# A change to a kernel

A Trainium2 kernel in raw Bass. Each change is traced through the code before it is run; then its result is given, and at the end why.

## The inputs

From the reference program:

~~~python
D_MODEL = 1024
BATCH = 1
SEQ = 512
DEPTH = 1
N_MEM = 256
D_MIX = D_MODEL
D_HYENA = D_MIX // 2
HYENA_GROUPS = 8
HYENA_ORDER = 2
D_MLSTM = D_MIX - D_HYENA
MLSTM_HEADS = 4
MLSTM_HEAD_DIM = D_MLSTM // MLSTM_HEADS
MLSTM_CHUNK = 64
FILTER_BANDS = 16
FILTER_EMB = 1 + 2 * FILTER_BANDS
FILTER_HIDDEN = 64
FILTER_DIRS = 2
FILTER_CH = HYENA_ORDER * FILTER_DIRS * D_HYENA
FILTER_OUT_SCALE = 0.05
DECAY_TARGET = 1e-2
SHORT_DECAY_PCT = 0.3
LONG_DECAY_PCT = 1.5
XATTN_HEADS = 4
XATTN_HEAD_DIM = D_MODEL // XATTN_HEADS
D_FF = 4 * D_MODEL
EPS = 1e-6
HY_COLS = (HYENA_ORDER + 1) * D_HYENA
ML_QK_COLS = 2 * D_MLSTM
ML_GATE_COLS = 4 * MLSTM_HEADS
D_IN_PROJ = HY_COLS + ML_QK_COLS + 2 * D_MLSTM + ML_GATE_COLS
CHUNK = 64
CONV_WIDTH = D_MODEL
CONV_GROUPS = 16
CONV_K = 3
LRU_WIDTH = D_MODEL
LRU_HEADS = 16
LRU_HEAD_DIM = LRU_WIDTH // LRU_HEADS
LRU_CONV_K = 4
LRU_C = 8.0
D_FF_2 = ((-(-8 * D_MODEL // 3)) + 255) // 256 * 256
RMS_EPS = 1e-6
def setup_inputs(seed=0):
    out = dict(first_inputs(seed))
    for name, value in second_inputs(seed + 1).items():
        if name != "x":
            out[name + "_2"] = value
    return out
def setup_inputs(seed=0):
    import zlib
    import numpy as np
    out = dict(_drawn_inputs(seed))
    spreads = {}
    factors = {'hy_filt_freq1': 8.0,
     'hy_filt_freq2': 8.0,
     'hy_norm_g': 4.124,
     'ml_conv_b': 4.245,
     'ml_norm_g': 3.862,
     'norm_x_g': 8.0,
     'norm_mem_g': 8.0,
     'norm_ff_g': 2.793,
     'lru_ba_2': 24.096,
     'lru_bx_2': 8.0,
     'gate_bias_2': 8.0,
     'ln2_g_2': 4.804}
    for name, (base, spread) in spreads.items():
        noise = np.random.default_rng([zlib.crc32(name.encode()), seed]).standard_normal(out[name].shape)
        drawn = base * np.exp(spread * noise) if base else spread * noise
        out[name] = jnp.asarray(drawn.astype(out[name].dtype))
    for name, factor in factors.items():
        out[name] = (out[name] * factor).astype(out[name].dtype)
    return out
~~~

## The kernel

This version passes the check below. Parts that the changes do not touch are left out, as marked.

~~~python
import math
from contextlib import ExitStack
import numpy as np
import concourse.bass as bass
from concourse import mybir
F32 = mybir.dt.float32
F32R = mybir.dt.float32r
ALU = mybir.AluOpType
ACT = mybir.ActivationFunctionType
AX = mybir.AxisListType
P = 128
T = 512
TT = T // P
D = 1024
KT = D // P
MEM = 256
# ... lines 17 to 30 stand in the diff
S_FF = S_XO + N_SQ
S_IN = S_FF + N_FF
S_MG = S_IN + N_IN
S_WO2 = S_MG + N_MG
# ... lines 35 to 44 stand in the diff
E_FF = E_XO + N_SQ
E_IN = E_FF + N_FF
E_MG = E_IN + N_IN
# ... lines 48 to 55 stand in the diff
           ("hy_g", 4), ("ml_g", 4), ("fb1", 1), ("fr1", 1), ("fb2", 1), ("fr2", 1), ("not0", 4))
COL = {}
_n = 0
# ... lines 59 to 68 stand in the diff
    def add(self, ins):
        ins.then_inc(self.sem, 1)
        self.n += 1
    def sync(self):
        self.eng.wait_ge(self.sem, self.off + self.n)
    def loop(self, times, per):
        return _ChainLoop(self, times, per)
class _ChainLoop:
    def __init__(self, chain, times, per):
        self.chain, self.times, self.per = chain, times, per
# ... lines 79 to 91 left out
def build(nc, A, out):
    ctx = ExitStack()
    with ctx:
        def at(name, cols, offset, dt=F32):
            return nc.alloc_sbuf_tensor_at("m_" + name, [P, cols], dt, offset=SBUF0 + offset)
# ... lines 97 to 104 stand in the diff
        YH = at("YH", KT * T, 160 * KB, F32R)
        YL = at("YL", KT * T, 176 * KB, F32R)
# ... lines 107 to 109 left out
        w3 = at("w3", 4 * T, 80 * KB)
        decay = at("decay", TT * T, 88 * KB)
# ... lines 112 to 138 stand in the diff
        K = at("K", KT * MEM, 48 * KB)
        V = at("V", 2 * D, 56 * KB)
        Q = at("Q", KT * T, 136 * KB)
        PR = at("PR", 2 * TT * MEM, 112 * KB)
        PT = at("PT", 2 * T, 120 * KB)
# ... lines 144 to 152 left out
        pA = at("pA", T + 2, 167 * KB)
        t2 = [at(f"t2_{i}", T, (170 + 2 * i) * KB) for i in range(11)]
# ... lines 155 to 169 stand in the diff
            return const[:, bass.ds(k + COL[name], 1)]
        ps = ctx.enter_context(nc.psum_tensor("ps", [P, 8, T], F32))
        def tile(buf, k):
            return buf[:, k * T:(k + 1) * T]
# ... lines 174 to 176 left out
        def dtile(buf, k):
            return buf[:, bass.ds(k * T, T)]
        def f(ap):
            return ap.bitcast(F32)
        landed = [sem(f"landed{i}") for i in range(RING)]
        hi_ready = sem("hi_ready")
        lo_ready = sem("lo_ready")
        pe_done = sem("pe_done")
        evac = sem("evac")
# ... lines 186 to 189 left out
        ld_skip = sem("ld_skip")
        ld_sel = sem("ld_sel")
        ld_mem = sem("ld_mem")
        dchain = sem("dchain")
# ... lines 194 to 204 left out
        norm_rstd = sem("norm_rstd")
# ... lines 206 to 213 stand in the diff
        g_rows = sem("g_rows")
        g_em = sem("g_em")
        g_cols = sem("g_cols")
        g_colsv = sem("g_colsv")
        m_qk = sem("m_qk")
        m_row = sem("m_row")
        m_arg = sem("m_arg")
        m_exp = sem("m_exp")
# ... lines 222 to 229 stand in the diff
        y_back = sem("y_back")
        mixed = sem("mixed")
        z_ready = sem("z_ready")
# ... lines 233 to 260 left out
        sp_exp = sem("sp_exp")
# ... lines 262 to 267 stand in the diff
            def load(n, slot):
                sp.dma_start(raw[:, slot * STRIP:(slot + 1) * STRIP], A["strips"][n]).then_inc(landed[slot], 16)
            for n in range(RING):
                load(n, n)
# ... lines 272 to 284 stand in the diff
                sp.dma_start(out[k], tile(h, k)).then_inc(stored, 16)
            sp.wait_ge(stored, 16 * KT)
        @block.gpsimd
        def _(pool):
            def low(slot):
                c = slice(slot * STRIP, (slot + 1) * STRIP)
                nc.gpsimd.tensor_tensor(w_lo[:, c], raw[:, c], f(w_hi[:, c]), ALU.subtract).then_inc(lo_ready, 1)
            full, rest = divmod(N_STRIPS, RING)
            with pool.Fori(0, full) as i:
                for u in range(RING):
                    pool.wait_ge(hi_ready, i * RING + u + 1)
                    low(u)
            for u in range(rest):
                pool.wait_ge(hi_ready, full * RING + u + 1)
                low(u)
        @block.tensor
        def _(pe):
            def three(dst, slot, k, xh, xl, first, last):
                c = slice(slot * STRIP + k * P, slot * STRIP + (k + 1) * P)
                pe.matmul(dst, w_hi[:, c], xh, start=first, stop=False)
                pe.matmul(dst, w_hi[:, c], xl, start=False, stop=False)
                return pe.matmul(dst, w_lo[:, c], xh, start=False, stop=last)
            def strip(n, slot, bank, xh, xl, kt=KT, taken=None, needs=None, counts=None, width=T):
                pe.wait_ge(lo_ready, n + 1)
                if taken is not None:
                    pe.wait_ge(evac, taken)
                if needs is not None:
                    pe.wait_ge(*needs)
                for k in range(kt):
                    if counts is not None:
                        pe.wait_ge(counts[0], counts[1] + (k + 1))
                    mm = three(ps[:, bank, 0:width], slot, k, xh[:, k * width:(k + 1) * width],
                               xl[:, k * width:(k + 1) * width], k == 0, k == kt - 1)
                mm.then_inc(pe_done, 1)
# ... lines 319 to 331 left out
            for tt in range(TT):
                for u in range(4):
# ... lines 334 to 340 left out
                    for mt in range(2):
                        for k in range(KT):
# ... lines 343 to 347 left out
                            mm = pe.matmul(dst, NL[:, a], w_hi[:, c], start=False, stop=(k == KT - 1))
# ... lines 349 to 353 left out
                for g in range(4):
                    mm = pe.matmul(ps[:, 4 + g, :], hid[0:64, tt * P:(tt + 1) * P],
                                   w3[0:64, g * T:(g + 1) * T], start=True, stop=True)
                mm.then_inc(f_tap, 1)
            pe.wait_ge(evac, E_SPEC)
            pe.wait_ge(f_pair, 2 * TT)
            for s in range(N_SPEC):
                n = S_SPEC + s
                pe.wait_ge(lo_ready, n + 1)
                if s >= 2:
                    pe.wait_ge(evac, E_SPEC + s - 1)
                for part in range(2 if s < 4 else 1):
                    for o in range(2):
                        for k in range(TT):
# ... lines 368 to 444 stand in the diff
                    if q >= 2:
                        pe.wait_ge(mixed, count0 + q - 1)
                    for tt in range(TT):
# ... lines 448 to 460 stand in the diff
                        for part in range(2):
                            for k in range(TT):
                                mm = three(ps[:, (j % 2) * 2 + part, :], n % RING, part * TT + k,
                                           tile(ZH, k), tile(ZL, k), k == 0, k == TT - 1)
                    else:
# ... lines 466 to 470 left out
                        for tt in range(TT):
                            for part in range(2):
                                b = (j % 2) * 2 + part
                                mm = three(ps[:, 4 + tt, :], n % RING, part * TT + tt, tile(QH, b), tile(QL, b),
                                           j == 0 and part == 0, j == 3 and part == 1)
                    mm.then_inc(pe_done, 1)
# ... lines 477 to 528 left out
            with pe.Fori(0, 4) as i:
                for v in range(2):
                    for u in range(6):
# ... lines 532 to 540 left out
                        for g in range(2):
                            mm = three(ps[:, 4 + g, :], s, g, uH[:], uL[:], True, True)
# ... lines 543 to 550 left out
            for size in FFN_CHUNKS:
# ... lines 552 to 556 left out
                with pe.Fori(0, 2) as i:
                    for u in range(4):
                        strip(i * 4 + (s + u), (s + u) % RING, u, FH, FL, kt=size, taken=i * 4 + (e + u - 3),
                              counts=(hidden, 32 + done) if u == 0 else None)
                s, e, done = s + 8, e + 8, done + size
# ... lines 562 to 580 stand in the diff
            def squares(first, times):
                with act.Fori(0, times) as i:
                    for u in range(4):
                        ahead_in(i, 4, first + u)
            act.dma_start(feat[:], A["feat"]).then_inc(ld_filt, 16)
            act.dma_start(const[:], A["const"]).then_inc(ld_filt, 16)
            act.dma_start(memf[:], A["mem"]).then_inc(ld_mem, 16)
            act.dma_start(w3[0:64, :], A["w3"]).then_inc(ld_filt, 16)
            act.dma_start(decay[:], A["decay"]).then_inc(ld_filt, 16)
# ... lines 590 to 599 left out
            for k in range(KT):
                act.dma_start(tile(x_in, k), A["x"][k]).then_inc(ld_x, 16)
            for s in range(N_SPEC):
                ahead(S_SPEC + s)
                act.wait_ge(pe_done, S_SPEC + s + 1)
                for part in range(2 if s < 4 else 1):
                    for o in range(2):
                        dst = HB[:, o * T:(o + 1) * T] if s == 4 else tile((Hc, Hs)[part], o * TT + s)
                        ins = act.activation(dst, ps[:, (s % 2) * 4 + part * 2 + o, :], ACT.Copy)
                        if o == 1 and (part == 1 or s == 4):
                            ins.then_inc(evac, 1)
# ... lines 611 to 652 stand in the diff
            act.wait_ge(mixed, 8)
            act.dma_start(h[:].rearrange("p (k t) -> p k t", k=KT), A["x"].rearrange("k p t -> p k t")
# ... lines 655 to 658 left out
            def exps(hd):
# ... lines 660 to 663 left out
                for tt in range(TT):
                    c = b * TT * MEM + tt * MEM
                    act.activation(PR[:, c:c + MEM], ps[:, b * 6 + tt // 2, (tt % 2) * MEM:(tt % 2 + 1) * MEM],
                                   ACT.Exp, bias=misc[:, b * 16 + 4 + tt:b * 16 + 5 + tt], scale=1.0 / 16,
                                   accum_out=misc[:, b * 16 + 8 + tt:b * 16 + 9 + tt]).then_inc(s_exp, 1)
# ... lines 669 to 725 left out
        def _(dve):
# ... lines 727 to 814 left out
            for tt in range(TT):
                for u in range(4):
                    n = tt * 4 + u
                    dve.wait_ge(pe_done, n + 1)
                    if n < 8:
                        dst, src = K[:, n * MEM:(n + 1) * MEM], ps[:, u, 0:MEM]
                    else:
                        dst = V[:].rearrange("p (a d) -> p a d", a=2)[:, :, (n - 8) * P:(n - 7) * P]
                        src = ps[:, u, 0:MEM].rearrange("p (a d) -> p a d", a=2)
                    dve.tensor_copy(dst, src).then_inc(evac, 1)
# ... lines 825 to 832 left out
            dve.sem_inc(norm_sum, 1)
# ... lines 834 to 862 stand in the diff
                q = slice(32 * d, 32 * d + 4)
                ch.add(dve.tensor_tensor(gF[g, d * T:(d + 1) * T], ps[q, 0, :], rstd[q, :], ALU.mult))
                q = slice(64 + 32 * d, 68 + 32 * d)
                ins = dve.tensor_tensor(gA[g, d * T:(d + 1) * T], ps[q, 0, :], rstd[q, :], ALU.mult)
                if d:
                    ins.then_inc(evac, 1)
                else:
# ... lines 870 to 882 stand in the diff
            def rows(buf, d):
# ... lines 884 to 890 left out
            for d in range(2):
                ch.add(dve.tensor_tensor_scan(rows(gE, d), rows(gA, d), rows(gA, d), 0.0, ALU.max, ALU.max))
            ch.sync()
# ... lines 894 to 975 stand in the diff
                    ch.add(ins)
            ins.then_inc(y_ready, 1)
# ... lines 978 to 994 stand in the diff
                for q, (kind, j) in enumerate(HY_ORDER):
                    if kind == "I":
                        continue
                    dve.wait_ge(pe_done, S_HY + o * N_HY + q + 1)
# ... lines 999 to 1003 left out
                    dve.tensor_tensor(tb, zs, tile(HB, o) if j == 0 else hc, ALU.mult).then_inc(evac, 1)
                    ch.sync()
                    dve.wait_ge(evac, E_HY + o * TT + j + 1)
# ... lines 1007 to 1330 left out
    inv = [[blk(inv_c, j, t) for t in range(TT)] + [blk(inv_s, j, t) for t in range(TT)] for j in range(TT)]
# ... lines 1332 to 1337 left out
    arg = (bands * w).astype(np.float32).astype(np.float64)
# ... lines 1339 to 1343 left out
def kernel(**inputs):
# ... lines 1345 to 1349 left out
    def strips(w, kt=8):
        k, n = w.shape
        s = w.reshape(k // P, P, n // P, P).transpose(2, 1, 0, 3).reshape(n // P, P, k)
        if k < STRIP:
            s = np.concatenate([s, np.zeros((n // P, P, STRIP - k), w.dtype)], axis=2)
        return s
    w_in = x["w_in"]
    gates = np.zeros((D, P), np.float32)
# ... lines 1358 to 1364 stand in the diff
    b_a, c_a, x_a, x_b, g_b, ga, gb = [strips(x["w_in_2"][:, i * D:(i + 1) * D]) for i in range(7)]
# ... lines 1366 to 1376 left out
    at = 0
# ... lines 1378 to 1383 left out
    const = np.zeros((P, NCOL + 4 * P), np.float32)
# ... lines 1385 to 1392 left out
    for i in range(3):
# ... lines 1394 to 1400 stand in the diff
    put("gbb", x["gate_bias_2"][1])
# ... lines 1402 to 1416 left out
    sel = np.zeros((4, 4, P), np.float32)
    for i in range(4):
        sel[i, i] = 1.0
# ... lines 1420 to 1435 left out
~~~

## The check

Each version is built for the chip and then run in the instruction-level simulator with its race detector on. The run must end, and the outputs must be finite and agree with the reference within bounds. A version can fail by a data race, a semaphore race, a deadlock, NaN or inf, wrong values, a read of memory that it has not written, or a refusal by the build. The simulator fills memory that was never written with NaN and refuses most reads of bytes that still belong to an earlier tile. The race detector takes semaphore waits and drains, with what follows from them, as order. Queue order serves between TensorE's matmuls and transposes, except in the row-tile case below; on another engine it does not order a compute instruction's write after an earlier compute instruction's read, whatever the distance. It also counts as data races, when nothing orders them, two engines on one PSUM bank and 32-partition quadrant, reads included; two matmuls from different row tiles of one tiling mode into one bank and quadrant; and two Pool instructions in which different Q7 cores both read or both write the same 16 partitions, the cores being counted from each operand's start partition. A wait on an engine's compute instruction covers its earlier compute instructions. Most reads of SBUF or PSUM bytes last written under another tensor's name are refused, padding included.

## Change 1, to the kernel above

~~~diff
--- before.py
+++ after.py
@@ -17,14 +17,15 @@
 EPS = 1e-6
 RING = 4
 STRIP = 8 * P
-N_SPEC, N_TM, N_QK, N_GATE, N_HY = 5, 20, 8, 1, 8
+N_SPEC, N_VO, N_QK, N_GATE, N_Z, N_HY = 5, 8, 8, 1, 12, 8
 N_KV, N_SQ, N_FF, N_IN, N_MG, N_FFN = 16, 8, 64, 48, 32, 68
 S_KV = 0
 S_SPEC = S_KV + N_KV
-S_TM = S_SPEC + N_SPEC
-S_QK = S_TM + N_TM
+S_VO = S_SPEC + N_SPEC
+S_QK = S_VO + N_VO
 S_GATE = S_QK + N_QK
-S_HY = S_GATE + N_GATE
+S_Z = S_GATE + N_GATE
+S_HY = S_Z + N_Z
 S_WOUT = S_HY + 2 * N_HY
 S_WQ = S_WOUT + N_SQ
 S_XO = S_WQ + N_SQ
@@ -35,10 +36,11 @@
 S_FFN = S_WO2 + N_SQ
 N_STRIPS = S_FFN + N_FFN
 E_SPEC = N_KV
-E_TM = E_SPEC + N_SPEC
-E_QK = E_TM + N_TM
+E_VO = E_SPEC + N_SPEC
+E_QK = E_VO + N_VO
 E_GATE = E_QK + N_QK
-E_HY = E_GATE + N_GATE
+E_Z = E_GATE + N_GATE
+E_HY = E_Z + N_Z
 E_WOUT = E_HY + 8
 E_WQ = E_WOUT + N_SQ
 E_XO = E_WQ + N_SQ
@@ -48,8 +50,11 @@
 E_WO2 = E_MG + N_MG
 E_FFN = E_WO2 + N_SQ
 HY_ORDER = [("F", 0), ("F", 1), ("I", 0), ("F", 2), ("I", 1), ("F", 3), ("I", 2), ("I", 3)]
+STEPS = 4 * 2 * TT
+BLOCKS = N_Z * KT
+BLOCKS_FIRST = 3 * KT
 FFN_CHUNKS = (8, 8, 6)
-COLUMNS = (("mix_g", 8), ("tc0", 20), ("tc1", 20), ("tc2", 20), ("tcb", 20), ("qc0", 8), ("qc1", 8), ("qc2", 8),
+COLUMNS = (("mix_g", 8), ("tc0", 12), ("tc1", 12), ("tc2", 12), ("tcb", 12), ("qc0", 8), ("qc1", 8), ("qc2", 8),
            ("qcb", 8), ("gate_b", 4), ("x_g", 8), ("mem_g", 8), ("ff_g", 8), ("fin_g", 8), ("ln1_g", 8),
            ("ca0", 8), ("ca1", 8), ("ca2", 8), ("cb0", 8), ("cb1", 8), ("cb2", 8), ("cb3", 8), ("cbb", 8),
            ("ba", 8), ("bx", 8), ("lam", 8), ("gba", 8), ("gbb", 8), ("ln2_g", 8), ("fin2_g", 8),
@@ -59,10 +64,14 @@
 for _name, _w in COLUMNS:
     COL[_name] = _n
     _n += _w
-NCOL = 384
+NCOL = 304
 assert _n <= NCOL
 KB = 1024
 SBUF0 = 16512
+def blocks_after(step):
+    return BLOCKS_FIRST + (BLOCKS - BLOCKS_FIRST) * (step + 1) // STEPS
+def first_step(blocks):
+    return next(n for n in range(STEPS) if blocks_after(n) >= blocks)
 class Chain:
     def __init__(self, eng, sem):
         self.eng, self.sem, self.n, self.off = eng, sem, 0, 0
@@ -97,8 +106,8 @@
         def sem(name):
             return ctx.enter_context(nc.semaphore(name))
         raw = at("raw", RING * STRIP, 0)
+        w_lo = at("w_lo", RING * STRIP, 0, F32R)
         w_hi = at("w_hi", RING * STRIP, 16 * KB, F32R)
-        w_lo = at("w_lo", RING * STRIP, 32 * KB, F32R)
         h = at("h", KT * T, 96 * KB)
         XH = at("XH", KT * T, 64 * KB, F32R)
         XL = at("XL", KT * T, 80 * KB, F32R)
@@ -112,27 +121,29 @@
         feat = at("feat", T + 2 * 64, 176 * KB)
         hid = at("hid", T, 179 * KB)
         red = at("red", T, 181 * KB)
-        Hc = at("Hc", 2 * TT * T, 152 * KB)
-        Hs = at("Hs", 2 * TT * T, 168 * KB)
-        HB = at("HB", 2 * T, 184 * KB)
-        TM = at("TM", 20 * T, 96 * KB)
-        QK = at("QK", 8 * T, 136 * KB)
-        cbuf = at("cbuf", 2 * T, 188 * KB)
-        pbuf = at("pbuf", T + 3, 192 * KB + 3584)
-        W = at("W", 8 * T, 64 * KB)
-        gF = at("gF", 2 * T, 80 * KB)
-        gA = at("gA", 2 * T, 84 * KB)
-        gM = at("gM", 2 * T, 88 * KB)
-        gE = at("gE", 2 * T, 92 * KB)
-        gX = at("gX", 2 * T, 64 * KB)
-        gY = at("gY", 2 * T, 68 * KB)
+        Hc = at("Hc", 2 * TT * T, 152 * KB + 128)
+        Hs = at("Hs", 2 * TT * T, 168 * KB + 128)
+        HB = at("HB", 2 * T, 184 * KB + 128)
+        TM = at("TM", 16 * T, 96 * KB)
+        VX = at("VX", 4 * TT * (P + 1), 128 * KB)
+        QK = at("QK", 8 * T, 136 * KB + 128)
+        cbuf = at("cbuf", 2 * T, 188 * KB + 128)
+        czA = at("czA", T, 46 * KB)
+        pbuf = at("pbuf", T + 2, 192 * KB + 5632)
+        W = at("W", 2 * 10 * P, 32 * KB)
+        gM = at("gM", 2 * T, 42 * KB)
+        gF = at("gF", 2 * T, 32 * KB)
+        gA = at("gA", 2 * T, 36 * KB)
+        gE = at("gE", 2 * T, 108 * KB)
+        gX = at("gX", 2 * T, 112 * KB)
+        gY = at("gY", 2 * T, 116 * KB)
         sel = at("sel", 4 * P, 192 * KB + 3584)
         ZH = at("ZH", TT * T, 136 * KB, F32R)
         ZL = at("ZL", TT * T, 144 * KB, F32R)
         QH = at("QH", 4 * T, 120 * KB, F32R)
         QL = at("QL", 4 * T, 128 * KB, F32R)
         skip = at("skip", 2 * T, 192 * KB + 3584)
-        ftmp = at("ftmp", 2 * T, 188 * KB)
+        ftmp = at("ftmp", 2 * T, 188 * KB + 128)
         memf = at("memf", KT * MEM, 152 * KB)
         NH = at("NH", KT * MEM, 160 * KB, F32R)
         NL = at("NL", KT * MEM, 168 * KB, F32R)
@@ -155,15 +166,16 @@
         e0 = at("e0", T, 192 * KB + 3584)
         e1 = at("e1", T, 192 * KB + 5632)
         small = 192 * KB
-        const = at("const", NCOL + 4 * P, small)
+        const = at("const", NCOL + 4 * P, small + 256)
+        sums = at("sums", 16, small + 256 + (NCOL + 4 * P) * 4)
         ident = const[:, NCOL:NCOL + P]
         ones = const[:, NCOL + P:NCOL + 2 * P]
         tri = [const[:, NCOL + 2 * P:NCOL + 3 * P], const[:, NCOL + 3 * P:NCOL + 4 * P]]
-        rstd = at("rstd", T, small + 7680)
-        s0 = at("s0", T, small + 9728)
-        s1 = at("s1", T, small + 11776)
-        acc = at("acc", T, small + 13824)
-        misc = at("misc", 88, small + 15872)
+        rstd = at("rstd", T, small + 7712)
+        s0 = at("s0", T, small + 9760)
+        s1 = at("s1", T, small + 11808)
+        acc = at("acc", T, small + 13856)
+        misc = at("misc", 80, small + 15904)
         def col(name, k=0, rows=P):
             return const[0:rows, COL[name] + k:COL[name] + k + 1]
         def dcol(name, k):
@@ -206,8 +218,11 @@
         x_ready = sem("x_ready")
         conv = sem("conv")
         t_done = sem("t_done")
-        tm_free = sem("tm_free")
+        vo_kept = sem("vo_kept")
         qk_free = sem("qk_free")
+        z_conv = sem("z_conv")
+        z_turned = sem("z_turned")
+        z_kept = sem("z_kept")
         g_abs = sem("g_abs")
         g_exp = sem("g_exp")
         g_ln = sem("g_ln")
@@ -222,8 +237,6 @@
         m_w = sem("m_w")
         m_out = sem("m_out")
         m_outused = sem("m_outused")
-        m_sig = sem("m_sig")
-        m_head = sem("m_head")
         n_inv = sem("n_inv")
         n_root = sem("n_root")
         y_ready = sem("y_ready")
@@ -262,6 +275,12 @@
         def causal(n):
             d, j = n // TT % 2, n % TT
             return slice(0, (j + 1) * P) if d else slice(j * P, T)
+        def weights(n, tt=None):
+            d, j, r = n // TT % 2, n % TT, causal(n)
+            at0 = P * (10 + j * (j + 1) // 2) if d else P * (TT * j - j * (j - 1) // 2)
+            if tt is None:
+                return W[:, at0:at0 + r.stop - r.start]
+            return W[:, at0 + tt * P - r.start:at0 + (tt + 1) * P - r.start]
         block = ctx.enter_context(nc.Block())
         @block.sync
         def _(sp):
@@ -272,13 +291,13 @@
             full, rest = divmod(N_STRIPS - RING, RING)
             with sp.Fori(0, full) as i:
                 for u in range(RING):
-                    sp.wait_ge(lo_ready, i * RING + u + 1)
+                    sp.wait_ge(pe_done, i * RING + u + 1)
                     sp.dma_start(raw[:, u * STRIP:(u + 1) * STRIP],
                                  A["strips"][bass.ds(i * RING + (RING + u), 1)].rearrange("a p c -> (a p) c")
                                  ).then_inc(landed[u], 16)
             for u in range(rest):
                 n = RING + full * RING + u
-                sp.wait_ge(lo_ready, n - RING + 1)
+                sp.wait_ge(pe_done, n - RING + 1)
                 load(n, u)
             for k in range(KT):
                 sp.wait_ge(y_final, k + 1)
@@ -368,77 +387,94 @@
                             mm = three(ps[:, (s % 2) * 4 + part * 2 + o, :], n % RING, part * TT + k,
                                        tap(part, 0, o * TT + k), tap(part, 1, o * TT + k), k == 0, k == TT - 1)
                 mm.then_inc(pe_done, 1)
-            pe.wait_ge(evac, E_TM)
+            pe.wait_ge(evac, E_VO)
             norm(1)
             pe.wait_ge(x_ready, KT)
-            def turn(m, two_before):
-                b = two_before % 2
-                pe.wait_ge(conv, m + 1)
-                pe.wait_ge(tm_free, m + 1)
+            def transposed(bank, b):
                 for tt in range(TT):
-                    mm = pe.transpose(ps[:, 4 + b, tt * P:(tt + 1) * P], cbuf[:, b * T + tt * P:b * T + (tt + 1) * P],
+                    mm = pe.transpose(ps[:, bank, tt * P:(tt + 1) * P], cbuf[:, b * T + tt * P:b * T + (tt + 1) * P],
                                       ident)
-                mm.then_inc(t_done, 1)
-            for u in range(4):
-                strip(S_TM + u, (S_TM + u) % RING, u, XH, XL, taken=E_TM + u - 3)
+                return mm
+            def turn(m):
+                pe.wait_ge(evac, E_VO + m + 1)
+                if m >= 2:
+                    pe.wait_ge(vo_kept, m - 1)
+                transposed(4 + m % 2, m % 2).then_inc(t_done, 1)
+            for u in range(N_VO):
+                strip(S_VO + u, (S_VO + u) % RING, u % 4, XH, XL, taken=E_VO + u - 3)
                 if u:
-                    turn(u - 1, u - 1)
-            with pe.Fori(1, N_TM // 4) as i:
-                for u in range(4):
-                    strip(i * 4 + (S_TM + u), (S_TM + u) % RING, u, XH, XL, taken=i * 4 + (E_TM + u - 3))
-                    turn(i * 4 + (u - 1), u + 1)
-            turn(N_TM - 1, N_TM - 1)
+                    turn(u - 1)
+            turn(N_VO - 1)
             square(S_QK, E_QK, XH, XL, N_QK)
             strip(S_GATE, S_GATE % RING, 0, XH, XL, taken=E_GATE - 3)
+            def z_turn(m):
+                pe.wait_ge(z_conv, m + 1)
+                if m:
+                    pe.wait_ge(z_kept, m)
+                else:
+                    pe.wait_ge(vo_kept, N_VO)
+                transposed(4, 0).then_inc(z_turned, 1)
+            def blocks(first, end):
+                for b in range(first, end):
+                    m, k = divmod(b, KT)
+                    n = S_Z + m
+                    if k == 0:
+                        pe.wait_ge(lo_ready, n + 1)
+                        pe.wait_ge(evac, E_Z + m - 1)
+                    if k == 4 and m:
+                        z_turn(m - 1)
+                    mm = three(ps[:, 2 + m % 2, :], n % RING, k, tile(XH, k), tile(XL, k), k == 0, k == KT - 1)
+                    if k == KT - 1:
+                        mm.then_inc(pe_done, 1)
+            blocks(0, BLOCKS_FIRST)
             pe.wait_ge(g_rows, 1)
-            pe.wait_ge(evac, E_HY)
             for q, src in enumerate((gA, gE)):
                 if q:
                     pe.wait_ge(g_em, 1)
                 for d in range(2):
                     for tt in range(TT):
                         c = q * 32 + (d * TT + tt) * 4
-                        mm = pe.transpose(ps[:, 5, c:c + 4], src[0:4, d * T + tt * P:d * T + (tt + 1) * P],
+                        mm = pe.transpose(ps[:, 7, c:c + 4], src[0:4, d * T + tt * P:d * T + (tt + 1) * P],
                                           ident[0:4, 0:4])
             mm.then_inc(g_cols, 1)
             pe.wait_ge(qk_free, N_QK + 2)
             pe.wait_ge(ld_sel, 16)
-            pe.wait_ge(tm_free, N_TM + 2)
-            def row(n):
-                if n:
-                    pe.wait_ge(m_arg, TT * n)
-                hd, d = divmod(n, 2)
-                pe.matmul(ps[:, 4, :], sel[0:4, hd * P:(hd + 1) * P], gM[0:4, d * T:(d + 1) * T],
+            def row(unit):
+                if unit:
+                    pe.wait_ge(m_arg, TT * unit)
+                hd, d = divmod(unit, 2)
+                pe.matmul(ps[:, 5, :], sel[0:4, hd * P:(hd + 1) * P], gM[0:4, d * T:(d + 1) * T],
                           start=True, stop=True).then_inc(m_row, 1)
+            def outputs(unit):
+                hd, d = divmod(unit, 2)
+                pe.wait_ge(m_w, TT * (unit + 1))
+                if unit:
+                    pe.wait_ge(m_outused, unit)
+                else:
+                    pe.wait_ge(g_colsv, 1)
+                for tt in range(TT):
+                    js = range(tt, TT) if d else range(tt + 1)
+                    for j in js:
+                        v = (hd * TT + j) * (P + 1)
+                        mm = pe.matmul(ps[:, 6 + tt // 2, (tt % 2) * 256:(tt % 2) * 256 + P + 1],
+                                       weights(unit * TT + j, tt), VX[:, v:v + P + 1],
+                                       start=(j == js[0]), stop=(j == js[-1]))
+                mm.then_inc(m_out, 1)
             row(0)
-            for hd in range(4):
-                if hd >= 1:
-                    pe.wait_ge(m_w, 2 * hd)
-                for j in range(TT):
-                    mm = pe.matmul(ps[:, j, :], QK[:, (4 + hd) * T + j * P:(4 + hd) * T + (j + 1) * P], tile(QK, hd),
-                                   start=True, stop=True)
-                mm.then_inc(m_qk, 1)
-                row(2 * hd + 1)
-                for d in range(2):
-                    pe.wait_ge(m_w, 2 * hd + d + 1)
-                    if hd >= 1:
-                        pe.wait_ge(m_outused, 2 * (hd - 1) + d + 1)
-                    elif d == 0:
-                        pe.wait_ge(g_colsv, 1)
-                    for tt in range(TT):
-                        js = range(tt + 1) if d == 0 else range(tt, TT)
-                        for j in js:
-                            wt = W[:, (d * TT + j) * T + tt * P:(d * TT + j) * T + (tt + 1) * P]
-                            pe.matmul(ps[:, 6 + d, tt * P:(tt + 1) * P], wt,
-                                      TM[:, (12 + hd) * T + j * P:(12 + hd) * T + (j + 1) * P],
-                                      start=(j == js[0]), stop=(j == js[-1]))
-                        for j in js:
-                            wt = W[:, (d * TT + j) * T + tt * P:(d * TT + j) * T + (tt + 1) * P]
-                            c = (hd * 2 + d) * TT + tt
-                            mm = pe.matmul(ps[:, 5, c:c + 1], wt, ones[:, 0:1], start=(j == js[0]), stop=(j == js[-1]))
-                    mm.then_inc(m_out, 1)
-                    if d == 0 and hd < 3:
-                        row(2 * hd + 2)
+            pe.wait_ge(evac, E_Z)
+            for n in range(STEPS):
+                hd, j, r = n // (2 * TT), n % TT, causal(n)
+                if n >= 2:
+                    pe.wait_ge(m_w, n - 1)
+                pe.matmul(ps[:, n % 2, r], QK[:, (4 + hd) * T + j * P:(4 + hd) * T + (j + 1) * P],
+                          QK[:, hd * T + r.start:hd * T + r.stop], start=True, stop=True).then_inc(m_qk, 1)
+                if n % TT == TT - 1 and n < STEPS - 1:
+                    row(n // TT + 1)
+                blocks(BLOCKS_FIRST if n == 0 else blocks_after(n - 1), blocks_after(n))
+                if n % TT == 0 and n:
+                    outputs(n // TT - 1)
+            z_turn(N_Z - 1)
+            outputs(7)
             def back(first, tiles, count0):
                 for q in range(4):
                     b = 6 + q % 2
@@ -448,13 +484,17 @@
                         c = (first + q) * T + tt * P
                         mm = pe.transpose(ps[:, b, tt * P:(tt + 1) * P], TM[:, c:c + P], ident)
                     mm.then_inc(y_back, 1)
-            pe.wait_ge(y_ready, 1)
-            back(16, 4, 0)
             for o in range(2):
                 pe.wait_ge(z_ready, TT * (o + 1))
+                if o == 0:
+                    pe.wait_ge(m_w, STEPS)
+                    pe.wait_ge(evac, E_HY)
                 for q, (kind, j) in enumerate(HY_ORDER):
                     n = S_HY + o * N_HY + q
                     pe.wait_ge(lo_ready, n + 1)
+                    if o == 0 and q == 2:
+                        pe.wait_ge(y_ready, 1)
+                        back(12, 4, 0)
                     if kind == "F":
                         if o or j >= 2:
                             pe.wait_ge(evac, E_HY + o * TT + j - 1)
@@ -562,19 +602,17 @@
             norm(6)
         @block.scalar
         def _(act):
-            def high(n, slot, count, after=None):
+            def high(n, slot, count):
                 act.wait_ge(landed[slot], count * 16)
-                if after is not None:
-                    act.wait_ge(pe_done, after)
                 c = slice(slot * STRIP, (slot + 1) * STRIP)
                 act.activation(w_hi[:, c], raw[:, c], ACT.Copy).then_inc(hi_ready, 1)
             def ahead(n):
                 m = n + 3
                 if m < N_STRIPS:
-                    high(m, m % RING, m // RING + 1, m - 3 if m >= RING else None)
+                    high(m, m % RING, m // RING + 1)
             def ahead_in(turn, per, n):
                 m = n + 3
-                high(None, m % RING, turn * (per // RING) + (m // RING + 1), turn * per + (m - 3))
+                high(None, m % RING, turn * (per // RING) + (m // RING + 1))
             def root(n, dst=rstd):
                 act.wait_ge(norm_inv, n + 1)
                 act.activation(dst[:], s0[:], ACT.Sqrt).then_inc(norm_rstd, 1)
@@ -611,42 +649,59 @@
                         else:
                             ins.then_inc(achain, 1)
             root(1)
-            act.sem_inc(tm_free, 2)
             act.sem_inc(qk_free, 2)
-            with act.Fori(0, N_TM // 4) as i:
-                for u in range(4):
-                    ahead_in(i, 4, S_TM + u)
-                    act.wait_ge(t_done, i * 4 + (u + 1))
-                    act.wait_ge(norm_rstd, 2)
-                    act.activation(dtile(TM, i * 4 + u), ps[:, 4 + u % 2, :], ACT.Copy).then_inc(tm_free, 1)
+            act.dma_start(sel[0:4, :], A["sel"]).then_inc(ld_sel, 16)
+            for u in range(N_VO):
+                ahead(S_VO + u)
+                act.wait_ge(t_done, u + 1)
+                if u < 4:
+                    vx = VX[:, u * TT * (P + 1):(u + 1) * TT * (P + 1)].rearrange("p (a c) -> p a c", a=TT)[:, :, 0:P]
+                    act.activation(vx, ps[:, 4 + u % 2, :].rearrange("p (a c) -> p a c", a=TT), ACT.Copy
+                                   ).then_inc(vo_kept, 1)
+                else:
+                    act.activation(tile(TM, 8 + u), ps[:, 4 + u % 2, :], ACT.Sigmoid).then_inc(vo_kept, 1)
             with act.Fori(0, N_QK // 4) as i:
                 for u in range(4):
                     ahead_in(i, 4, S_QK + u)
-                    act.wait_ge(conv, i * 4 + (N_TM + u + 1))
+                    act.wait_ge(conv, i * 4 + (u + 1))
                     act.wait_ge(norm_rstd, 2)
                     act.activation(dtile(QK, i * 4 + u), cbuf[:, (u % 2) * T:(u % 2 + 1) * T], ACT.Silu
                                    ).then_inc(qk_free, 1)
             act.wait_ge(qk_free, N_QK + 2)
             ahead(S_GATE)
+            ahead(S_Z)
             act.wait_ge(g_abs, 1)
-            act.dma_start(sel[0:4, :], A["sel"]).then_inc(ld_sel, 16)
-            act.wait_ge(tm_free, N_TM + 2)
-            for hd in range(4):
-                act.activation(tile(TM, 16 + hd), tile(TM, 16 + hd), ACT.Sigmoid).then_inc(m_sig, 1)
             act.activation(gX[0:4, :], gX[0:4, :], ACT.Exp, scale=-1.0).then_inc(g_exp, 1)
             act.wait_ge(g_exp, 1)
             act.activation(gX[0:4, :], gX[0:4, :], ACT.Ln, bias=1.0).then_inc(g_ln, 1)
             act.wait_ge(g_rows, 1)
             act.activation(gE[0:4, :], gE[0:4, :], ACT.Exp, scale=-1.0).then_inc(g_em, 1)
-            for n in range(4 * 2 * TT):
+            def keep(m):
+                act.wait_ge(z_turned, m + 1)
+                act.activation(tile(TM, m), ps[:, 4, :], ACT.Copy).then_inc(z_kept, 1)
+            ahead(S_Z + 1)
+            keep(0)
+            ahead(S_Z + 2)
+            keep(1)
+            act.wait_ge(g_cols, 1)
+            for n in range(STEPS):
                 act.wait_ge(m_arg, n + 1)
                 e = (s0, s1)[n % 2][:, causal(n)]
                 act.activation(e, e, ACT.Exp).then_inc(m_exp, 1)
+                for m in range(2, N_Z):
+                    if m > 2 and first_step(m * KT + 1) == n - 1:
+                        ahead(S_Z + m)
+                    if m < N_Z - 1 and first_step(m * KT + 13) == n - 1:
+                        keep(m)
+            keep(N_Z - 1)
+            act.wait_ge(z_conv, N_Z)
+            act.wait_ge(m_row, 8)
+            act.dma_start(skip[:], A["skip"]).then_inc(ld_skip, 16)
+            ahead(S_HY)
+            ahead(S_HY + 1)
             act.wait_ge(n_inv, 1)
             act.activation(misc[:, 0:16], misc[:, 16:32], ACT.Sqrt).then_inc(n_root, 1)
-            act.wait_ge(m_out, 8)
-            act.dma_start(skip[:], A["skip"]).then_inc(ld_skip, 16)
-            for q in range(2 * N_HY):
+            for q in range(2, 2 * N_HY):
                 ahead(S_HY + q)
             act.wait_ge(n_inv, 2)
             act.activation(misc[:, 0:32], misc[:, 32:64], ACT.Sqrt).then_inc(n_root, 1)
@@ -834,29 +889,48 @@
             for k in range(KT):
                 split(tile(XH, k), tile(XL, k), tile(x_in, k), col("mix_g", k), x_ready)
             norm(1)
-            dve.wait_ge(pe_done, S_TM)
+            dve.wait_ge(pe_done, S_VO)
             ch.add(dve.memset(pbuf[:], 0.0))
-            ch.sync()
-            def convolved(first_s, first_e, first_m, tiles, cols, slot_free):
-                with ch.loop(tiles // 4, 8) as i:
-                    for u in range(4):
-                        m = i * 4 + u
-                        dve.wait_ge(pe_done, i * 4 + (first_s + u + 1))
-                        dve.tensor_tensor(pbuf[:, 1:T + 1], ps[:, u, :], rstd[:], ALU.mult).then_inc(evac, 1)
-                        dve.wait_ge(evac, i * 4 + (first_e + u + 1))
-                        ch.add(dve.tensor_scalar(s0[:], pbuf[:, 1:T + 1], dcol(cols + "1", m), dcol(cols + "b", m),
-                                                 ALU.mult, ALU.add))
-                        ch.sync()
-                        ch.add(dve.scalar_tensor_tensor(s1[:], pbuf[:, 0:T], dcol(cols + "0", m), s0[:],
-                                                        ALU.mult, ALU.add))
-                        ch.sync()
-                        dve.wait_ge(slot_free, i * 4 + (u + 1))
-                        dve.scalar_tensor_tensor(cbuf[:, (u % 2) * T:(u % 2 + 1) * T], pbuf[:, 2:T + 2],
-                                                 dcol(cols + "2", m), s1[:], ALU.mult, ALU.add).then_inc(conv, 1)
-                        dve.wait_ge(conv, i * 4 + (first_m + u + 1))
-            convolved(S_TM, E_TM, 0, N_TM, "tc", tm_free)
-            dve.wait_ge(tm_free, N_TM + 2)
-            convolved(S_QK, E_QK, N_TM, N_QK, "qc", qk_free)
+            ch.add(dve.memset(VX[:].rearrange("p (a c) -> p a c", c=P + 1)[:, :, P:P + 1], 1.0))
+            ch.sync()
+            for u in range(N_VO):
+                dve.wait_ge(pe_done, S_VO + u + 1)
+                if u >= 2:
+                    dve.wait_ge(t_done, u - 1)
+                dve.tensor_tensor(cbuf[:, (u % 2) * T:(u % 2 + 1) * T], ps[:, u % 4, :], rstd[:], ALU.mult
+                                  ).then_inc(evac, 1)
+            dve.wait_ge(t_done, N_VO)
+            with ch.loop(N_QK // 4, 8) as i:
+                for u in range(4):
+                    m = i * 4 + u
+                    dve.wait_ge(pe_done, i * 4 + (S_QK + u + 1))
+                    dve.tensor_tensor(pbuf[:, 1:T + 1], ps[:, u, :], rstd[:], ALU.mult).then_inc(evac, 1)
+                    dve.wait_ge(evac, i * 4 + (E_QK + u + 1))
+                    ch.add(dve.tensor_scalar(s0[:], pbuf[:, 1:T + 1], dcol("qc1", m), dcol("qcb", m),
+                                             ALU.mult, ALU.add))
+                    ch.sync()
+                    ch.add(dve.scalar_tensor_tensor(s1[:], pbuf[:, 0:T], dcol("qc0", m), s0[:], ALU.mult, ALU.add))
+                    ch.sync()
+                    dve.wait_ge(qk_free, i * 4 + (u + 1))
+                    dve.scalar_tensor_tensor(cbuf[:, (u % 2) * T:(u % 2 + 1) * T], pbuf[:, 2:T + 2],
+                                             dcol("qc2", m), s1[:], ALU.mult, ALU.add).then_inc(conv, 1)
+                    dve.wait_ge(conv, i * 4 + (u + 1))
+            dve.wait_ge(qk_free, N_QK + 2)
+            def z_convolved(m):
+                dve.wait_ge(pe_done, S_Z + m + 1)
+                if m:
+                    dve.wait_ge(z_conv, m)
+                dve.tensor_tensor(pbuf[:, 1:T + 1], ps[:, 2 + m % 2, :], rstd[:], ALU.mult).then_inc(evac, 1)
+                dve.wait_ge(evac, E_Z + m + 1)
+                ch.add(dve.tensor_scalar(czA[:], pbuf[:, 1:T + 1], col("tc1", m), col("tcb", m), ALU.mult, ALU.add))
+                ch.sync()
+                ch.add(dve.scalar_tensor_tensor(cbuf[:, T:2 * T], pbuf[:, 0:T], col("tc0", m), czA[:],
+                                                ALU.mult, ALU.add))
+                ch.sync()
+                if m:
+                    dve.wait_ge(z_turned, m)
+                dve.scalar_tensor_tensor(cbuf[:, 0:T], pbuf[:, 2:T + 2], col("tc2", m), cbuf[:, T:2 * T],
+                                         ALU.mult, ALU.add).then_inc(z_conv, 1)
             g = slice(0, 4)
             dve.wait_ge(pe_done, S_GATE + 1)
             for d in range(2):
@@ -870,13 +944,14 @@
                     ch.add(ins)
             ch.add(dve.memset(gM[:], 0.0))
             ch.sync()
-            dve.wait_ge(evac, E_HY)
+            dve.wait_ge(evac, E_Z)
             for d in range(2):
                 for buf, k in ((gF, d), (gA, 2 + d)):
                     x = buf[g, d * T:(d + 1) * T]
                     ch.add(dve.tensor_scalar(x, x, col("gate_b", k, 4), None, ALU.add))
             ch.sync()
             dve.scalar_tensor_tensor(gX[g, :], gF[g, :], -1.0, gF[g, :], ALU.mult, ALU.max).then_inc(g_abs, 1)
+            z_convolved(0)
             dve.wait_ge(g_ln, 1)
             ch.add(dve.scalar_tensor_tensor(gY[g, :], gF[g, :], 0.0, gX[g, :], ALU.min, ALU.subtract))
             ch.sync()
@@ -894,82 +969,98 @@
             ch.add(dve.tensor_scalar(gM[g, :], gE[g, :], -1.0, None, ALU.mult))
             ch.sync()
             dve.tensor_tensor(gE[g, :], gE[g, :], gF[g, :], ALU.add).then_inc(g_rows, 1)
+            z_convolved(1)
+            z_convolved(2)
             dve.wait_ge(g_cols, 1)
-            dve.tensor_copy(misc[:, 0:64], ps[:, 5, 0:64]).then_inc(g_colsv, 1)
+            dve.tensor_copy(misc[:, 0:64], ps[:, 7, 0:64]).then_inc(g_colsv, 1)
             dve.wait_ge(g_colsv, 1)
             def arg(n):
                 hd, d, j = n // (2 * TT), n // TT % 2, n % TT
                 dve.wait_ge(m_row, n // TT + 1)
                 c = (d * TT + j) * 4 + hd
-                dve.tensor_scalar((s0, s1)[n % 2][:, causal(n)], ps[:, 4, causal(n)], misc[:, c:c + 1], 0.0,
+                dve.tensor_scalar((s0, s1)[n % 2][:, causal(n)], ps[:, 5, causal(n)], misc[:, c:c + 1], 0.0,
                                   ALU.add, ALU.min).then_inc(m_arg, 1)
             def weigh(n):
-                hd, d, j = n // (2 * TT), n // TT % 2, n % TT
+                unit, d, j = n // TT, n // TT % 2, n % TT
                 e = (s0, s1)[n % 2]
                 dve.wait_ge(m_exp, n + 1)
                 c = slice(j * P, (j + 1) * P)
                 ch.add(dve.tensor_tensor(e[:, c], e[:, c], tri[d], ALU.mult))
                 ch.sync()
-                dve.wait_ge(m_qk, hd + 1)
-                if hd:
-                    dve.wait_ge(m_out, 2 * (hd - 1) + d + 1)
-                r = causal(n)
-                ins = dve.scalar_tensor_tensor(W[:, (d * TT + j) * T + r.start:(d * TT + j) * T + r.stop],
-                                               ps[:, j, r], float(P) ** -0.5, e[:, r], ALU.mult, ALU.mult)
-                if j == TT - 1:
-                    ins.then_inc(m_w, 1)
-                    dve.wait_ge(m_w, n // TT + 1)
-                else:
-                    ch.add(ins)
-                    ch.sync()
-            def outputs(hd):
-                dve.wait_ge(m_out, 2 * hd + 2)
-                den, inv = misc[:, 64:72], misc[:, 72:80]
-                ch.add(dve.tensor_copy(den, ps[:, 5, hd * 8:hd * 8 + 8]))
+                dve.wait_ge(m_qk, n + 1)
+                if unit >= 2:
+                    dve.wait_ge(m_out, unit - 1)
+                dve.scalar_tensor_tensor(weights(n), ps[:, n % 2, causal(n)], float(P) ** -0.5, e[:, causal(n)],
+                                         ALU.mult, ALU.mult).then_inc(m_w, 1)
+            def outputs(unit):
+                hd, d = divmod(unit, 2)
+                dve.wait_ge(m_out, unit + 1)
+                num = ps[:, 6:8, :].rearrange("p a (b c) -> p (a b) c", b=2)
+                den, inv = misc[:, 64:68], misc[:, 72:76]
+                raw_den = num[:, :, P:P + 1].rearrange("p a c -> p (a c)")
+                ch.sync()
+                ch.add(dve.tensor_copy(den, raw_den))
                 ch.sync()
                 ch.add(dve.scalar_tensor_tensor(den, den, -1.0, den, ALU.mult, ALU.max))
                 ch.sync()
-                ch.add(dve.tensor_tensor(den, den, misc[:, 32 + hd:64:4], ALU.max))
+                ch.add(dve.tensor_tensor(den, den, misc[:, 32 + d * 16 + hd:48 + d * 16:4], ALU.max))
                 ch.sync()
                 ch.add(dve.reciprocal(inv, den))
                 ch.sync()
-                for d in range(2):
-                    for tt in range(TT):
-                        c = slice(tt * P, (tt + 1) * P)
-                        r = misc[:, 72 + d * TT + tt:73 + d * TT + tt]
-                        if d == 0:
-                            ins = dve.tensor_scalar(acc[:, c], ps[:, 6, c], r, None, ALU.mult)
-                        else:
-                            ins = dve.scalar_tensor_tensor(acc[:, c], ps[:, 7, c], r, acc[:, c], ALU.mult, ALU.add)
-                        if tt < TT - 1:
-                            ch.add(ins)
-                    ins.then_inc(m_outused, 1)
-                    ch.sync()
-                    dve.wait_ge(m_outused, 2 * hd + d + 1)
-                dve.wait_ge(m_sig, hd + 1)
-                o = tile(TM, 16 + hd)
+                for tt in range(TT):
+                    c = slice(tt * P, (tt + 1) * P)
+                    r = misc[:, 72 + tt:73 + tt]
+                    if d == 0:
+                        ins = dve.tensor_scalar(acc[:, c], num[:, tt, 0:P], r, None, ALU.mult)
+                    else:
+                        ins = dve.scalar_tensor_tensor(acc[:, c], num[:, tt, 0:P], r, acc[:, c], ALU.mult, ALU.add)
+                    if tt < TT - 1:
+                        ch.add(ins)
+                ins.then_inc(m_outused, 1)
+                ch.sync()
+                dve.wait_ge(m_outused, unit + 1)
+                if d == 0:
+                    return
+                dve.wait_ge(vo_kept, 4 + hd + 1)
+                o = tile(TM, 12 + hd)
                 ch.add(dve.tensor_tensor(o, o, acc[:], ALU.mult))
                 ch.sync()
-                ch.add(dve.tensor_tensor(rstd[:], o, o, ALU.mult))
-                ch.sync()
-                ch.add(dve.tensor_reduce(gF[:, hd * TT:(hd + 1) * TT], rstd[:].rearrange("p (a c) -> p a c", a=TT),
+                ch.add(dve.tensor_tensor(acc[:], o, o, ALU.mult))
+                ch.sync()
+                ch.add(dve.tensor_reduce(sums[:, hd * TT:(hd + 1) * TT], acc[:].rearrange("p (a c) -> p a c", a=TT),
                                          AX.X, ALU.add))
-            for n in range(4 * 2 * TT):
-                if n == 0:
-                    arg(0)
-                if n + 1 < 4 * 2 * TT:
+            arg(0)
+            for n in range(STEPS):
+                if n + 1 < STEPS:
+                    if n:
+                        dve.wait_ge(m_w, n)
                     arg(n + 1)
                 weigh(n)
-                if n % (2 * TT) == TT - 1 and n > 2 * TT:
-                    outputs(n // (2 * TT) - 1)
-            outputs(3)
-            ch.sync()
-            ch.add(dve.tensor_scalar(misc[:, 16:32], gF[:, 0:16], 1.0 / P, EPS, ALU.mult, ALU.add))
+                if n % TT == 1 and n > TT:
+                    outputs(n // TT - 1)
+                for m in range(3, N_Z):
+                    if min(first_step((m + 1) * KT) + 1, STEPS - 1) == n:
+                        z_convolved(m)
+            def tview(first, tt):
+                return TM[:, first * T:(first + 4) * T].rearrange("p (j t c) -> p j t c", j=4, t=TT)[:, :, tt, :]
+            def v3(ap):
+                return ap.rearrange("p (j c) -> p j c", c=P)
+            def z_pair(tt):
+                ch.add(dve.tensor_copy(v3(tile(ZH, tt)), tview(0, tt)))
+                ch.sync()
+                dve.tensor_tensor(v3(tile(ZL, tt)), tview(0, tt), v3(f(tile(ZH, tt))), ALU.subtract
+                                  ).then_inc(z_ready, 1)
+            dve.wait_ge(z_kept, 4)
+            for tt in range(TT):
+                z_pair(tt)
+            outputs(7)
+            ch.sync()
+            ch.add(dve.tensor_scalar(misc[:, 16:32], sums[:], 1.0 / P, EPS, ALU.mult, ALU.add))
             ch.sync()
             dve.reciprocal(misc[:, 16:32], misc[:, 16:32]).then_inc(n_inv, 1)
             dve.wait_ge(n_root, 1)
             for hd in range(4):
-                o = tile(TM, 16 + hd).rearrange("p (a c) -> p a c", a=TT)
+                o = tile(TM, 12 + hd).rearrange("p (a c) -> p a c", a=TT)
                 r = misc[:, hd * TT:(hd + 1) * TT].rearrange("p (a c) -> p a c", c=1).to_broadcast([P, TT, P])
                 ins = dve.tensor_tensor(o, o, r, ALU.mult)
                 if hd < 3:
@@ -978,17 +1069,7 @@
             for q in range(4):
                 dve.wait_ge(y_back, q + 1)
                 split(tile(XH, 4 + q), tile(XL, 4 + q), ps[:, 6 + q % 2, :], col("ml_g", q), mixed)
-            def tview(first, tt):
-                return TM[:, first * T:(first + 4) * T].rearrange("p (j t c) -> p j t c", j=4, t=TT)[:, :, tt, :]
-            def v3(ap):
-                return ap.rearrange("p (j c) -> p j c", c=P)
-            def z_pair(tt):
-                ch.add(dve.tensor_copy(v3(tile(ZH, tt)), tview(0, tt)))
-                ch.sync()
-                dve.tensor_tensor(v3(tile(ZL, tt)), tview(0, tt), v3(f(tile(ZH, tt))), ALU.subtract
-                                  ).then_inc(z_ready, 1)
-            for tt in range(TT):
-                z_pair(tt)
+            dve.wait_ge(z_kept, N_Z)
             ta, tb = ftmp[:, 0:T], ftmp[:, T:2 * T]
             dve.wait_ge(ld_skip, 16)
             for o in range(2):
@@ -1358,7 +1439,7 @@
     for at, g in ((0, 1), (32, 3), (64, 0), (96, 2)):
         gates[:, at:at + 4] = w_in[:, 3584 + 4 * g:3584 + 4 * g + 4]
     parts = [strips(x["xa_wk"]), strips(x["xa_wv"]), spec,
-             strips(w_in[:, 0:1536]), strips(w_in[:, 2560:3584]), strips(w_in[:, 1536:2560]), strips(gates),
+             strips(w_in[:, 2560:3584]), strips(w_in[:, 1536:2560]), strips(gates), strips(w_in[:, 0:1536]),
              order, order, strips(x["w_out"]), strips(x["xa_wq"]), strips(x["xa_wo"])]
     for c in range(4):
         parts += [strips(x["ff_w1"][:, c * D:(c + 1) * D]), strips(x["ff_w2"][c * D:(c + 1) * D])]
@@ -1394,7 +1475,6 @@
         put(f"tc{i}", x["hy_conv_w"][i])
         put(f"qc{i}", x["ml_conv_w"][i])
         put(f"ca{i}", x["conv_a_w_2"][i])
-    const[:, COL["tc1"] + 12:COL["tc1"] + 20] = 1.0
     for i in range(4):
         put(f"cb{i}", x["conv_b_w_2"][i])
     put("gba", x["gate_bias_2"][0])
~~~

### Trace

1. Hunks in order.
 - Constants: the TM strips split into VO (8) and Z (12). S_VO=21, S_QK=29, S_GATE=37, S_Z=38, S_HY=50, and E_VO=21, E_QK=29, E_GATE=37, E_Z=38, E_HY=50.
 - STEPS=32, BLOCKS=96, BLOCKS_FIRST=24. The tc columns shrink to 12 and NCOL becomes 304.
 - SBUF: w_lo aliases raw. W, gF, gA, gM, czA go to 32-48 KB. TM shrinks to 16 tiles. VX is new at 128 KB. QK, Hc, Hs, HB, cbuf, ftmp shift by 128 B. const, sums, pbuf, rstd, s0, s1, acc, misc move.
 - Semaphores: vo_kept, z_conv, z_turned, z_kept are new. tm_free, m_sig, m_head are gone.
 - SP reloads on pe_done. ACT `high` loses its pe_done wait.
 - PE: VO turns on banks 4/5, Z strips on 2/3, Z turns on 4, rows on 5, scores on 0/1, outputs on 6/7.
 - ACT: VX/sigmoid evacuation, `keep`, interleaved `ahead`. DVE: QK loop, `z_convolved`, per-unit `outputs`, earlier `z_pair`.
 - Host: strip order follows, and the identity tap for tc1 is removed.

2. Does w_lo over raw break the ring? Pool's `low` reads raw and writes w_lo over the same slice, after hi_ready, so ACT has already read raw. PE reads w_lo, and the SP reload waits `pe_done >= n-RING+1`. For n=4 that is 1, strip 0 finished. ACT's w_hi rewrite waits landed, which follows that pe_done. The dropped `after` wait is thus implied.

3. Do the constants fit? Columns: 8+48+32+4+40+64+56+16 = 268, below 304. const is (304+512)*4 = 3264 B from 192K+256 to 192K+3520, and sums ends at +3584, where sel starts. sel ends at +5632. pbuf is 514*4 = 2056 B, to +7688. rstd starts at +7712 and misc ends at 15904+320 = 16224. The total 16512+196608+16224 = 229344 B is 32 B under 229376.

4. Low region: W is 20*128*4 = 10240 B, 32K to 42K, then gM to 46K, czA to 48K, then K. W overwrites gF and gA. PE reads gA before `g_cols`, which DVE waits on, and g_cols also covers the last gF read through g_rows. gE, gX, gY lie in TM tiles 6-11. ACT waits `g_cols, 1` before `keep(2)` and later ones.

5. VO phase. u=0 uses bank 0 and u=4 waits evac 22, which frees bank 0. DVE's cbuf slot for u=2 waits t_done 1. turn(2) waits vo_kept 1. At the last, turn(7) waits evac 29 and vo_kept 6. The VX memset touches only column 128 of each block and ACT writes 0:128, so the bytes are disjoint.

6. QK and gate: the slot wait `qk_free >= m+1` with the initial 2 gives m-1 Silus done, which frees slot m%2. The gate strip waits evac 34, QK m=4 evacuated from bank 0. The chain loop adds 2*4 = 8, as declared.

7. Z pipeline, possible deadlock. z_convolved(3) runs at DVE step 4, (4) at 8, (5) at 11, (6) at 15, (7) at 18, (10) at 29, (11) at 31. PE's z_turn(3) comes in step 5, z_turn(4) in 9, z_turn(5) in 12, z_turn(10) in 30. Each needed convolution is at an earlier or equal DVE step, and row() is issued before blocks(). keep(2) sits in ACT step 3, before z_turn(3) needs z_kept 3. keep(10) sits in step 31. `ahead(S_Z+3..11)` each need a strip finished a step earlier. No cycle appears.

8. Z buffers: bank 2 for m=2 waits evac 39, z0 evacuated. pbuf and cbuf[T:2T] reuse waits `z_conv, m`, and cbuf[0:T] waits `z_turned, m`. rstd is no longer scratch, so it survives to m=11.

9. Steps: scores for n use bank n%2 after m_w n-1. arg(n+1) waits m_w n. row(1) waits m_arg 4. W for unit 2 waits m_out 1. weights(): d=0 starts at blocks 0,4,7,9 and d=1 at 10,11,13,16, which agrees with causal(). Two groups per bank in outputs() run one after the other. The Trainium skill on PSUM says that first_mm clears bits and leaves data, so the finished half survives.

10. DVE outputs(unit): PE writes banks 6/7 again only after `m_outused, unit`. den, inv and acc reuse follows ch.sync and the m_outused wait. Closed by those lines.

11. skip's DMA overlaps sel and pbuf. ACT waits z_conv 12 and m_row 8 first, which covers the last readers of both.

12. The moved z_pair: which bytes does it write, and who still reads them? `ZH = at("ZH", TT * T, 136 * KB, F32R)` starts at 136K = 139264. `VX = at("VX", 4 * TT * (P + 1), 128 * KB)` holds 4*4*129 = 2064 floats = 8256 B, from 131072 to 139328. The overlap is 64 B: VX columns 2048 to 2063. They belong to hd=3, j=3, whose v = 15*129 = 1935, span 1935:2064. The ones column (2063) is among them.

13. Does an order protect them? PE reads that block in outputs(6) and outputs(7). outputs(6) is covered: DVE at n=29 waits m_out 7. outputs(7) is issued after z_turn(11) and waits only m_w 32 and m_outused 7. On DVE the end of the loop is z_convolved(11), then `dve.wait_ge(z_kept, 4)`, four z_pair(tt), and only then `outputs(7)` with its `m_out` wait of 8. z_pair(0)'s `tensor_copy(v3(tile(ZH, tt)), ...)` writes columns from 0 upward of ZH, including those 64 B. Its ch.sync waits cover DVE work only. z_kept 4 was met around step 10, and it implies PE up to z_turn(3). z_turned 11 and m_qk 32 precede outputs(7) as well. Nothing holds the write behind PE's unit 7 read, and PE does not wait on z_ready before that read.

14. Is the read real for unit 7? d=1, so js = range(tt, 4) includes j=3 for every tt. Four matmuls read VX[:, 1935:2064]. The write and those reads are unordered. In one timing PE would read bytes last written as ZH, which is also refusable. The QK overlap with ZH and ZL is safe: weigh(31) waited m_qk 32.

15. Remaining: QH over TM 12-15 follows y_back 4 through the splits. back(12,...) waits y_ready, which DVE reaches without HY work. Neither adds a fault.

16. Weighing: the only fault found is the 64-byte overlap of VX with ZH, where DVE's early z_pair(0) and PE's outputs(7) have no wait between them on any schedule. It should be reported as a data race. The stale-name read is the second form of the same fault, and wrong values would be the third.

Verdict before the run: it fails with a data race (chance of passing: 5 in 100).

### Result

The version failed with a data race.

~~~text
RaceCondition: Single-core race (core 0)
READ(m_VX_70) without proper synchronization with prior op WRITE(m_ZH_83) which is DVE instruction #443, but this READ is only synchronized with DVE instructions through #442.
Prior Instruction I-6652 : DVE TensorCopy wait:S[z_kept]>=4 out=[dt.float32r@m_ZH_83_set:[[2048, 128], [1, 512]]] in=[dt.float32@m_TM_69_set:[[8192, 128], [512, 4], [1, 128]]]  update:S[dchain]++1
Current Instruction I-2076 :  PE Matmult out=[dt.float32@ps_set+3072:[[4096, 128], [1, 129]]] in=[dt.float32@m_VX_70_set+1935:[[2064, 128], [1, 129]], dt.float32@m_W_75_set+2048:[[2560, 128], [1, 128]]] start_tensor_calc=False stop_tensor_calc=True tile_size=(128, 128) tile_position=(0, 0) 
~~~

## Trying a fix

Steps 12 to 14 found this fault: the message's WRITE of m_ZH_83 is z_pair(0), released by z_kept 4, and its READ of m_VX_70 at offset 1935 is outputs(7) on PE. A repair must put m_out 8 before that write; a wait leaves the layout alone.

~~~diff
--- before.py
+++ after.py
@@ -1051,4 +1051,5 @@
                 dve.tensor_tensor(v3(tile(ZL, tt)), tview(0, tt), v3(f(tile(ZH, tt))), ALU.subtract
                                   ).then_inc(z_ready, 1)
+            dve.wait_ge(m_out, 8)
             dve.wait_ge(z_kept, 4)
             for tt in range(TT):
~~~

The eighth m_out follows every read of VX, so no write of ZH can meet one. The new risk is a deadlock, but outputs(7) on PE needs only m_w 32, m_outused 7 and z_turn(11), all supplied before the new wait or by ACT alone; z_ready is not among them. QL also lies over VX, but is written after DVE's outputs(7). A later fault behind left-out HY lines remains possible. Chance of passing: 88 in 100.

The patched version passed the check.

The run confirms the missing order: with `dve.wait_ge(m_out, 8)` the race is gone, and no deadlock appears in the simulator; the patched version was not run on a chip. It cures the fault but orders more than needed: only the first copy of `z_pair(0)` writes over VX, yet all four pairs now wait, giving up their overlap with unit 7. The layout, where ZH still starts 64 B before VX ends, is another place to mend, so the try's "A repair must" is too strong: without shared bytes that write would need no such wait. The forecast's order for QL's writes rests on left-out lines.

## Why change 1 failed

The rule, from the stated check, is that a semaphore wait or a drain, or what follows from them, must order one engine's write and another engine's access to the same bytes. Before the change TM ended at 136 KB, where ZH starts, and the four `z_pair` calls came after `outputs(3)` with its `m_out` wait of 8. The change took away both protections. The values could be wrong on a chip too: the Trainium skill's architecture overview calls unsynced access to the same memory a real hazard, and late V columns and the ones column could be overwritten.

The trace in hindsight. The trace's verdict before the run was right, and steps 12 and 13 decided it; step 14's j=3 read is the one in the message. Step 13 is false where it says "z_kept 4 was met around step 10": `first_step(37)` is 5, so `keep(3)` falls at ACT n=6. The finding does not depend on it. Step 1 lists `sums` among the buffers that move, but it is new. Step 15 is false where it says that DVE reaches `y_ready` "without HY work": it waits on `n_root`, which ACT gives after `ahead(S_HY + 1)`, and the strip awaited there is loaded only at `pe_done` 51, when PE has finished the first HY strip. PE runs that strip before `back(12, 4, 0)`, so no deadlock follows. The result settles the open choice in step 14: the checker reports the unordered pair as a data race, not a stale-name read. The patched version's pass supports, in the simulator, the absence of a deadlock (step 7) and of a second race, and the space sum in step 3.

To carry over. When a change adds, grows or moves a buffer, or moves an access to one, compare in bytes its range with that of every tensor placed near or over it. Where two engines use shared bytes and one of them writes, find the wait or drain, or what follows from them, that orders the two.
